# Two-layer network of mixers, feed-forward, routed experts and context streams

A Trainium2 kernel in Tile, and a series of changes to it. Each change is traced through the code, then its result is given.

The kernel runs two residual streams of 256 tokens by 1024 features, with mixers, a gated feed-forward and eight routed experts. Most weight products go through `mm3`, which adds three matmuls of high and low `F32R` parts into one PSUM accumulator, after `wparts` has loaded and split the weights. ScalarE and VectorE evacuate PSUM, apply activations and gates, and add into the residual tiles. Each stream is a Python generator wrapped in a `Task`; `use` selects the `Res` whose pools its tiles come from, and `weave` interleaves steps at the `yield` points. Dependencies between tile accesses and the release of pool slots order the instructions.

## The inputs

The reference program's inputs, by name, type and shape:

~~~text
x: float32 [1, 256, 1024]
c: float32 [1, 1024]
ada_w: float32 [2, 1024, 6144]
ada_b: float32 [2, 6144]
mix_norm_g: float32 [2, 1024]
ffn_norm_g: float32 [2, 1024]
w_in: float32 [2, 1024, 1792]
pool_w: float32 [2, 4, 64, 64]
pool_scale: float32 [2, 256]
conv_w: float32 [2, 31, 384]
conv_b: float32 [2, 384]
conv_ln_g: float32 [2, 384]
conv_ln_b: float32 [2, 384]
sgu_ln_g: float32 [2, 384]
sgu_ln_b: float32 [2, 384]
sgu_w: float32 [2, 6, 128, 128]
sgu_b: float32 [2, 6, 128]
w_out: float32 [2, 1024, 1024]
ffn_w_gate: float32 [1, 1024, 2816]
ffn_w_up: float32 [1, 1024, 2816]
ffn_w_down: float32 [1, 2816, 1024]
router_w: float32 [1, 1024, 8]
router_b: float32 [1, 8]
moe_w_gate: float32 [1, 8, 1024, 3584]
moe_w_up: float32 [1, 8, 1024, 3584]
moe_w_down: float32 [1, 8, 3584, 1024]
final_norm_g: float32 [1024]
c_2: float32 [1, 1024]
ctx_2: float32 [1, 256, 1024]
c_ctx_2: float32 [1024]
w_mod_2: float32 [2, 1024, 6144]
b_mod_2: float32 [2, 6144]
norm_g_2: float32 [2, 4, 1024]
w_in_2: float32 [2, 1024, 3584]
w_out_2: float32 [2, 1024, 1024]
hg_lb_logits_2: float32 [2, 2, 512]
hg_onorm_2: float32 [2, 128]
da_lambda_2: float32 [2, 4, 32]
da_subln_2: float32 [2, 64]
w_ffn_in_2: float32 [2, 1024, 5632]
w_ffn_out_2: float32 [2, 2816, 1024]
~~~

## The kernel

This version passes the check below. Parts that the changes do not touch are left out, as marked.

~~~python
import math
from contextlib import ExitStack
import numpy as np
import concourse.bass as bass
import concourse.tile as tile
from concourse import mybir
F32 = mybir.dt.float32
F32R = mybir.dt.float32r
I32 = mybir.dt.int32
U8 = mybir.dt.uint8
AF = mybir.ActivationFunctionType
ALU = mybir.AluOpType
AX = mybir.AxisListType
P = 128
D = 1024
T = 256
DEPTH = 2
EPS = 1e-6
CONV_K = 31
HALO = CONV_K // 2
KO = [0, 1, 5, 6, 7, 2, 3, 4]
KO2 = [6, 7, 4, 5, 0, 1, 2, 3]
LEVELS = [64, 32, 16, 8, 4, 2, 1]
N_EXP = 8
LB_LAYER = 1
W_BUFS, H_BUFS, S_BUFS = (4, 4), (4, 3), (12, 21, 6, 8)
K_BUFS, G_BUFS, M_BUFS, A_BUFS, T_BUFS = (4, 3), (3, 3), (8, 5), (2, 2), (2, 1, 1)
PP_SPEC = []
for _l in range(2):
    PP_SPEC += [(f"gm{_l}", 8), (f"gf{_l}", 8), (f"psc{_l}", 2), (f"cw{_l}", 93), (f"cb{_l}", 3),
                (f"clg{_l}", 3), (f"clb{_l}", 3), (f"sb{_l}", 6), (f"g0_{_l}", 8), (f"g2_{_l}", 8),
                (f"ab{_l}", 32), (f"mb{_l}", 32)]
PP_SPEC += [("c", 8), ("c2", 16), ("rw", 64)]
PP_OFF = {}
_o = 0
for _n, _w in PP_SPEC:
    PP_OFF[_n] = (_o, _w)
    _o += _w
PP_W = _o
CC_SPEC = [("ident", 128), ("ones", 128), ("tri", 128), ("iota", 128), ("rev8", 8), ("psum", 3), ("pick1", 4), ("pick2", 8)]
CC_OFF = {}
_o = 0
for _n, _w in CC_SPEC:
    CC_OFF[_n] = (_o, _w)
    _o += _w
CC_W = _o
LATE = mybir.DependencyInfo(mybir.DependencyClass.Sync, mybir.DependencyReason.DATA)
class Mods:
    pass
class Res:
    def __init__(self, w, h, a, aw, e, sc, t, s, st, sa, sb, k, g, m):
        self.w, self.h, self.a, self.aw, self.e, self.sc, self.t = w, h, a, aw, e, sc, t
        self.s, self.st, self.sa, self.sb, self.k, self.g, self.m = s, st, sa, sb, k, g, m
        self.sl = st
        self.i = {}
    def turn(self, kind):
        pools = getattr(self, kind)
        i = self.i.get(kind, 0)
        self.i[kind] = i + 1
        return pools[i % len(pools)]
class Task:
    def __init__(self, b, gen, res, key):
        self.b, self.gen, self.res, self.key, self.at = b, gen, res, key, None
    def step(self, n=1):
        for _ in range(n):
            self.b.use(self.res, self.key)
            self.at = next(self.gen, "end")
        return self.at
    def run(self, label="end"):
        while self.at != label and self.step() != label:
            pass
class Builder:
    def __init__(self, tc, A, out, es, taps=None):
        self.tc, self.nc, self.A, self.out = tc, tc.nc, A, out
        self.taps = taps or {}
        E = es.enter_context
        def pool(name, bufs, **kw):
            return E(tc.tile_pool(name=name, bufs=bufs, **kw))
        self.cp = pool("cp", 1)
        self.xp = pool("xp", 8)
        self.dp = pool("dp", 1, space=bass.MemoryType.DRAM)
        w = [pool(f"w{i}", n) for i, n in enumerate(W_BUFS)]
        h = [pool(f"h{i}", n) for i, n in enumerate(H_BUFS)]
        sp = [pool(f"s{i}", n) for i, n in enumerate(S_BUFS)]
        k = [pool(f"k{i}", n) for i, n in enumerate(K_BUFS)]
        g = [pool(f"g{i}", n) for i, n in enumerate(G_BUFS)]
        m = [pool(f"m{i}", n) for i, n in enumerate(M_BUFS)]
        a = [pool(f"a{i}", n, space=bass.MemoryType.PSUM) for i, n in enumerate(A_BUFS)]
        pt = [pool(f"t{i}", n, space=bass.MemoryType.PSUM) for i, n in enumerate(T_BUFS)]
        a0, a1, t0, t1, t2 = [a[0]], [a[1]], [pt[0]], [pt[1]], [pt[2]]
        s0, s1, s2, s3 = sp
        self.R0 = Res(w[:1], h[:1], a0, a0, a0, a0, t0, s0, s0, s2, s0, k[0], g[0], m[0])
        self.R1 = Res(w[1:], h[1:], a1, a1, a1, a1, t1 + t2, s1, s3, s1, s1, k[1], g[1], m[1])
        self.RF = Res(w[1:], h[1:], a1, a1, a1, a1, t1, s1, s1, s1, s1, k[1], g[1], m[1])
        self.RM = Res(w[:1], h[:1], t0, a0, a0, a0, t2, s3, s2, s2, s3, k[0], g[0], m[0])
        self.RN = Res(w, h, t0 + a1, a0, a0, a0, t2 + t1, s3, s2, s2, s3, k[0], g[0], m[0])
        self.RL = Res(w, h, a0, a0 + a1, a1, t1 + t2, t0, s1, s0, s2, s3, k[0], g[0], m[0])
        self.R1.sl = s1
        self.xpools = [s0, s1]
        self.R = self.R0
        self.n = 0
        self.mark = None
        self.key = None
        self.prio = {"lead": 0, "fill": 1000000}
    def use(self, res, key):
        if self.key is not None:
            self.prio[self.key] = self.tc.cur_priority
        self.R, self.key = res, key
        self.tc.cur_priority = self.prio[key]
    def tile(self, pool, cols, dt=F32):
        self.n += 1
        return pool.tile([P, cols], dt, tag=pool.name, name=f"{pool.name}t{self.n}")
    @staticmethod
    def shaped(v, shape):
        v = v[:, :int(np.prod(shape))]
        if len(shape) == 2:
            v = v.rearrange("p (a b) -> p a b", a=shape[0])
        elif len(shape) == 3:
            v = v.rearrange("p (a b c) -> p a b c", a=shape[0], b=shape[1])
        return v
    def s2(self, *shape, dt=F32, pool=None):
        return self.shaped(self.tile(pool or self.R.s, 512, dt), shape)
    def st(self, *shape, dt=F32):
        return self.s2(*shape, dt=dt, pool=self.R.st)
    def sa(self, *shape, dt=F32):
        return self.s2(*shape, dt=dt, pool=self.R.sa)
    def sb(self, *shape, dt=F32):
        return self.s2(*shape, dt=dt, pool=self.R.sb)
    def k2(self, *shape):
        return self.s2(*shape, pool=self.R.k)
    def g1(self, w=256, dt=F32):
        return self.tile(self.R.g, 256, dt)[:, :w]
    def m1(self, w, dt=F32):
        return self.tile(self.R.m, 16, dt)[:, :w]
    def acc(self, *shape, kind="a"):
        return self.shaped(self.tile(self.R.turn(kind), 512), shape)
    def tp(self, *shape):
        return self.shaped(self.tile(self.R.turn("t"), 512), shape)
    ms = tp
    def dram(self, rows, cols=512):
        self.n += 1
        return self.dp.tile([rows, cols], F32, tag=f"dt{self.n}", name=f"dt{self.n}")
    def pp(self, name):
        o, w = PP_OFF[name]
        return self.ppt[:, o:o + w]
    def cc(self, name):
        o, w = CC_OFF[name]
        return self.cct[:, o:o + w]
    def tap(self, name, ap):
        if name in self.taps:
            self.nc.sync.dma_start(self.taps[name], ap)
    def tapx(self, name, xs):
        for t in range(2):
            for n in range(2):
                self.tap(f"{name}_{t}_{n}", xs[t][n])
    def wtile(self):
        return self.tile(self.R.turn("w"), 1024)
    def wload(self, dram):
        kt, n = dram.shape[1], dram.shape[2]
        v = self.wtile()[:, :kt * n].rearrange("p (k n) -> p k n", k=kt)
        self.nc.sync.dma_start(v, dram)
        return v
    def htile(self):
        return self.tile(self.R.turn("h"), 1024, F32R)
    def wparts(self, dram):
        kt, n = dram.shape[1], dram.shape[2]
        st = max(1, 1024 // n)
        for k0 in range(0, kt, st):
            ks = min(st, kt - k0)
            src = self.wload(dram[:, k0:k0 + ks])
            h, l = (self.shaped(self.htile(), (ks, n)) for _ in range(2))
            self.split(h, l, src)
            yield k0, ks, h, l
    def mm3(self, ps, lh, ll, rh, rl, first, last, start=None):
        mm = self.nc.tensor.matmul
        before = self.mark
        skip = start is not None
        i = mm(ps, lh, rh, start=start if skip else first, stop=False, skip_group_check=skip)
        if first:
            self.mark = i
            if start is False:
                self.tc.add_manual_dep(i.ins, before.ins.name, LATE, reason="order of the starts in a bank")
        mm(ps, lh, rl, start=False, stop=False, skip_group_check=skip)
        mm(ps, ll, rh, start=False, stop=last, skip_group_check=skip)
    def late(self, dma):
        self.tc.add_manual_dep(dma.ins, self.mark.ins.name, LATE, reason="buffers of loads that could go far ahead")
    def half_rsqrt(self, h, w):
        V = self.nc.vector
        j = self.m1(w, I32)
        V.tensor_scalar(j, h.bitcast(I32), -0.5, float(0x5F3759DF - 0x400000 - 2 ** 31), op0=ALU.mult, op1=ALU.add)
        y = j.bitcast(F32)
        for _ in range(3):
            t, z = self.m1(w), self.m1(w)
            V.tensor_tensor(t, y, y, op=ALU.mult)
            V.tensor_tensor(t, t, h, op=ALU.mult)
            V.scalar_tensor_tensor(z, t, 1.5, y, op0=ALU.subtract, op1=ALU.mult)
            y = z
        return y
    def rsqrt(self, x, w, n):
        h = self.m1(w)
        self.nc.vector.tensor_scalar(h, x, 0.5 / n, 0.5 * EPS, op0=ALU.mult, op1=ALU.add)
        return self.half_rsqrt(h, w)
    def sumsq(self, x, out):
        j = self.st(512)
        self.nc.scalar.activation(j, x, AF.Square, scale=math.sqrt(0.5 / D), accum_out=out)
    def rstd(self, ss):
        h = self.m1(2)
        self.nc.vector.scalar_tensor_tensor(h, ss[:, 0], 0.5 * EPS, ss[:, 1], op0=ALU.add, op1=ALU.add)
        return self.half_rsqrt(h, 2)
    def rstd_rows(self, xs):
        ss = self.m1(4).rearrange("p (n t) -> p n t", n=2)
        for t in range(2):
            for n in range(2):
                self.sumsq(xs[t][n], ss[:, n, t:t + 1])
        return self.rstd(ss)
    def split(self, out_h, out_l, src):
        self.nc.scalar.copy(out_h, src)
        self.nc.vector.tensor_sub(out_l, src, out_h)
    def xnorm(self, xs, pool=None):
        r = self.rstd_rows(xs)
        xn = [[None, None], [None, None]]
# ... lines 222 to 229 left out
        return xn
    def affine_f32(self, ps, kp, Aff, Bff, pool=None):
        hf = self.s2(2, ps.shape[2], pool=pool or self.R.st)
        for q in range(2):
# ... lines 234 to 240 left out
        return hf
    def affine_split(self, ps, kp, Aff, Bff, pool=None):
        hf = self.affine_f32(ps, kp, Aff, Bff)
        w = ps.shape[2]
        hh, hl = self.s2(2, w, dt=F32R, pool=pool), self.s2(2, w, dt=F32R, pool=pool)
        self.split(hh, hl, hf)
        return hh, hl
    def norm_affine(self, xs, Aff, Bff):
        xn = self.xnorm(xs)
        idn = self.cc("ident")
        H = []
# ... lines 252 to 259 left out
        return H
    def Hk(self, H, k, sl=slice(0, 256)):
        hh, hl = H[k // 2]
        return hh[:, k % 2, sl], hl[:, k % 2, sl]
    def conds(self):
        self.ct = self.cp.tile([P, 8, 32], F32, name="conds")
        self.nc.vector.memset(self.ct, 0.0)
        for name, o, n in (("c2", 0, 2), ("c", 2, 1)):
            self.nc.scalar.activation(self.ct[:, :, o:o + n], self.pp(name).rearrange("p (k c) -> p k c", k=8), AF.Silu)
    def new_mods(self, ncond, bias):
# ... lines 270 to 275 left out
        m.pp = self.cp.tile([P, 4, 8, ncond], F32, name=f"modpp{self.n}")
        m.gates = {}
        return m
    def gemv_step(self, m, c, A, name, l, grow):
        b, r = divmod(c, 6)
        if r < 4:
            self.shift_scale(m, b, r, A[f"{name}_s"][l, b, r])
        else:
            self.gate_row(m, b, r - 4, A[f"{name}_g"][l, b, r - 4], A[f"{name}_b"][l:l + 1], grow)
# ... lines 285 to 301 left out
    def gate_row(self, m, b, half, w_dram, b_dram, grow):
        nc, nr = self.nc, m.nc
        V = nc.vector
# ... lines 305 to 326 left out
    def affine(self, m, which, i, gname):
        self.n += 1
        a = self.cp.tile([P, 8], F32, name=f"aff{self.n}")
        self.nc.vector.scalar_tensor_tensor(a, m.pp[:, 2 * which + 1, :, i], 1.0, self.pp(gname),
                                            op0=ALU.add, op1=ALU.mult)
        b = self.cp.tile([P, 8], F32, name=f"bff{self.n}")
        self.nc.vector.tensor_copy(b, m.pp[:, 2 * which, :, i])
        return a, b
    def proj(self, *a):
        for _ in self.proj_parts(*a):
            pass
    def proj_parts(self, H, w, n, evac, kind="a"):
        ps = [self.acc(n, kind=kind) for _ in range(2)]
        for pc in range(2):
            for k0, ks, h, l in self.wparts(w[:, pc * 4:pc * 4 + 4]):
                for t in range(2):
                    for j in range(ks):
                        k = pc * 4 + k0 + j
                        lh, ll = self.Hk(H, k, slice(t * 128, t * 128 + 128))
                        self.mm3(ps[t], lh, ll, h[:, j], l[:, j], k == 0, k == 7)
                yield
        for t in range(2):
            evac(t, ps[t])
    def glu_evac(self, ps, w=256):
        sg = self.g1()
        self.nc.scalar.activation(sg, ps[:, :256], AF.Silu)
        a = self.g1()
        self.nc.vector.tensor_mul(a, ps[:, 256:], sg)
        return a
    def ffn(self, H, gu, dn, nu, part, size=2):
        idn = self.cc("ident")
        act = {}
        secs = [range(u, min(nu, u + size)) for u in range(0, nu, size)]
        nsec = len(secs)
        def unit(u):
            ps = [self.acc(2, 256, kind="aw") for _ in range(2)]
            for pc in range(2):
                for k0, ks, h, l in self.wparts(gu[u][:, pc * 4:pc * 4 + 4]):
                    for j in range(ks):
                        k = pc * 4 + k0 + j
                        rh, rl = self.Hk(H, k)
                        for blk in range(4):
                            sl = slice(blk * 128, blk * 128 + 128)
                            self.mm3(ps[blk // 2][:, blk % 2], h[:, j, sl], l[:, j, sl], rh, rl, k == 0, k == 7,
                                     start=k == 0 and blk % 2 == 0)
            a = self.k2(2, 256)
            self.nc.scalar.activation(a, ps[0], AF.Silu)
            self.nc.vector.tensor_mul(a, ps[1], a)
            ah, al = self.sa(2, 256, dt=F32R), self.sa(2, 256, dt=F32R)
            self.split(ah, al, a)
            act[u] = (ah, al)
        def down(si, n):
            sec = secs[si]
            ka, kb = 2 * sec[0], 2 * sec[-1] + 2
            ps = [self.acc(512, kind="aw") for _ in range(2)]
            for k1 in range(ka, kb, 4):
                for k0, ks, h, l in self.wparts(dn[n, :, k1:min(kb, k1 + 4)]):
                    for t in range(2):
                        for j in range(ks):
                            k = k1 + k0 + j
                            ah, al = act[k // 2]
                            sl = slice(t * 128, t * 128 + 128)
                            self.mm3(ps[t], ah[:, k % 2, sl], al[:, k % 2, sl], h[:, j], l[:, j], k == ka, k == kb - 1)
            for t in range(2):
                part(si, nsec, t, n, ps[t])
        todo = [("u", u) for u in secs[0]]
        for si in range(nsec):
            nxt = list(secs[si + 1]) if si + 1 < nsec else []
            todo += [("u", u) for u in nxt[:1]] + [("d", (si, 0)), ("d", (si, 1))] + [("u", u) for u in nxt[1:]]
        for kind, i in todo:
            unit(i) if kind == "u" else down(*i)
            yield
    def wout(self, M, w, korder, done):
        for k in korder:
            if not isinstance(M[k], tuple):
# ... lines 402 to 404 left out
                self.split(h, lo, v)
                for q, j in enumerate(ks):
                    M[j] = (h[:, q], lo[:, q])
        for n in range(2):
            ps = [self.acc(512, kind="aw") for t in range(2)]
            for pc in range(2):
                for k0, ks, h, l in self.wparts(w[n, :, pc * 4:pc * 4 + 4]):
                    for t in range(2):
                        for j in range(ks):
                            i = pc * 4 + k0 + j
                            lh, ll = (x[:, t * 128:t * 128 + 128] for x in M[korder[i]])
                            self.mm3(ps[t], lh, ll, h[:, j], l[:, j], i == 0, i == 7)
            done(n, ps)
            yield
    def add_gated(self, xs, t, n, ps, G):
        V = self.nc.vector
        y = self.st(512)
        V.tensor_mul(y, ps, G)
        V.tensor_add(xs[t][n], y, xs[t][n])
    def mixer1(self, l, H, M):
        nc, A = self.nc, self.A
        V, S, idn = nc.vector, nc.scalar, self.cc("ident")
        mix = {}
        glu, gt = [], []
        for i in range(3):
            g = self.sa(288)
            nc.gpsimd.memset(g[:, 0:HALO], 0.0)
            nc.gpsimd.memset(g[:, HALO + T:2 * HALO + T], 0.0)
            gt.append(g)
        wa = A["win_a"][l]
        pool_a = []
        for i in range(4):
            ps = [self.acc(256) for _ in range(2)]
            for k0, ks, h, lw in self.wparts(wa[i]):
                for half in range(2):
                    for j in range(ks):
                        k = k0 + j
                        sl = slice(half * 128, half * 128 + 128)
                        if i < 3:
                            rh, rl = self.Hk(H, k)
                            self.mm3(ps[half], h[:, j, sl], lw[:, j, sl], rh, rl, k == 0, k == 7)
                        else:
                            lh, ll = self.Hk(H, k, sl)
                            self.mm3(ps[half], lh, ll, h[:, j], lw[:, j], k == 0, k == 7)
            if i < 3:
                sg = self.g1()
                S.activation(sg, ps[1], AF.Sigmoid)
                V.tensor_mul(gt[i][:, HALO:HALO + T], ps[0], sg)
            else:
                for t in range(2):
                    a = self.s2(256)
                    S.copy(a, ps[t])
                    pool_a.append(a)
            if i % 2:
                yield
            if i == 3:
                self.pooling(l, pool_a, mix)
        lng, lnb = self.k2(384), self.k2(384)
        nc.gpsimd.dma_start(lng, A["sgu_ln_g"][l:l + 1].to_broadcast([P, 384]))
        nc.gpsimd.dma_start(lnb, A["sgu_ln_b"][l:l + 1].to_broadcast([P, 384]))
        wb = A["win_b"][l]
        vln, us = [], []
        def v_evac(t, ps):
            st, mv = self.m1(6), self.m1(2)
            V.bn_stats(st, ps)
            V.bn_aggr(mv, st)
            r = self.rsqrt(mv[:, 1:2], 1, 1)
            x = self.s2(384)
            V.tensor_scalar(x, ps, mv[:, 0:1], r, op0=ALU.subtract, op1=ALU.mult)
            V.tensor_mul(x, x, lng)
            V.tensor_add(x, x, lnb)
            vln.append(x)
        def u_evac(t, ps):
            x = self.sa(384)
            S.copy(x, ps)
            us.append(x)
# ... lines 481 to 488 left out
        for t in range(2):
# ... lines 490 to 493 left out
            o = self.s2(384)
            sb = self.pp(f"sb{l}")
            for h in range(6):
                sl = slice(h * 64, h * 64 + 64)
                V.scalar_tensor_tensor(o[:, sl], pg[:, sl], sb[:, h:h + 1], us[t][:, sl], op0=ALU.add, op1=ALU.mult)
            outc.append(o)
        for c0, cn in ((0, 2), (2, 1)):
            ps = self.tp(cn, 256)
            for q in range(cn):
                for t in range(2):
                    nc.tensor.transpose(ps[:, q, t * 128:t * 128 + 128], outc[t][:, (c0 + q) * 128:(c0 + q + 1) * 128], idn)
            f = self.s2(cn, 256)
            S.copy(f, ps)
            for q in range(cn):
                mix[5 + c0 + q] = f
        yield
        cw, cb = self.pp(f"cw{l}"), self.pp(f"cb{l}")
        ys = []
        for i in range(3):
            y = self.g1()
            V.tensor_scalar(y, gt[i][:, 0:T], cw[:, i * 31:i * 31 + 1], cb[:, i:i + 1], op0=ALU.mult, op1=ALU.add)
            for j in range(1, CONV_K):
                V.scalar_tensor_tensor(y, gt[i][:, j:j + T], cw[:, i * 31 + j:i * 31 + j + 1], y,
                                       op0=ALU.mult, op1=ALU.add)
            ys.append(y)
        pt = [self.tp(384) for _ in range(2)]
        yn = []
        for t in range(2):
            for i in range(3):
                nc.tensor.transpose(pt[t][:, i * 128:i * 128 + 128], ys[i][:, t * 128:t * 128 + 128], idn)
            st, mv = self.m1(6), self.m1(2)
            V.bn_stats(st, pt[t])
            V.bn_aggr(mv, st)
            r = self.rsqrt(mv[:, 1:2], 1, 1)
            x = self.s2(384)
            V.tensor_scalar(x, pt[t], mv[:, 0:1], r, op0=ALU.subtract, op1=ALU.mult)
            yn.append(x)
        lg, lb = self.pp(f"clg{l}"), self.pp(f"clb{l}")
        for c0, cn in ((0, 2), (2, 1)):
            ps = self.tp(cn, 256)
            f = self.s2(cn, 256)
            for q in range(cn):
                i = c0 + q
                for t in range(2):
                    nc.tensor.transpose(ps[:, q, t * 128:t * 128 + 128], yn[t][:, i * 128:i * 128 + 128], idn)
                S.activation(f[:, q], ps[:, q], AF.Silu, bias=lb[:, i:i + 1], scale=lg[:, i:i + 1])
            ch, cl = self.s2(cn, 256, dt=F32R), self.s2(cn, 256, dt=F32R)
            self.split(ch, cl, f)
            for q in range(cn):
                mix[2 + c0 + q] = (ch[:, q], cl[:, q])
        M.update(mix)
        yield
    def pooling(self, l, pool_a, mix):
        nc, A = self.nc, self.A
        bands = [self.wload(A["bands"][:, t]) for t in range(2)]
        pw = self.k2(256)
        nc.gpsimd.dma_start(pw, A["pool_w"][l])
        psc = self.pp(f"psc{l}")
        o = self.s2(2, 256)
        for g2 in range(2):
            pd = self.tp(256)
            for gg in range(2):
                g = 2 * g2 + gg
                for t in range(2):
                    nc.tensor.matmul(pd[gg * 64:gg * 64 + 64], pool_a[t][:, g * 64:g * 64 + 64],
                                     bands[t][:, g], start=t == 0, stop=t == 1)
            df = self.g1()
            nc.scalar.copy(df, pd)
            po = self.tp(256)
            nc.tensor.matmul(po, pw[:, g2 * 128:g2 * 128 + 128], df, start=True, stop=True)
            nc.scalar.activation(o[:, g2], po, AF.Copy, scale=psc[:, g2:g2 + 1])
            mix[g2] = o
    def block1_mix(self, xs, m, l):
        a, b = self.affine(m, 0, 0, f"gm{l}")
        H = self.norm_affine(xs, a, b)
        self.M1 = M = {}
        yield
        yield from self.mixer1(l, H, M)
    def block1_out(self, xs, m, l):
        M = self.M1
        def done(n, ps):
            G = self.gate_bc(m, 2, 0, n)
            for t in range(2):
                self.add_gated(xs, t, n, ps[t], G)
        yield from self.wout(M, self.A["wout"][l], KO, done)
    def block1_ffn(self, xs, m):
        a, b = self.affine(m, 1, 0, "gf0")
        H = self.norm_affine(xs, a, b)
        yield
        G = [self.gate_bc(m, 5, 0, n) for n in range(2)]
        def part(si, nsec, t, n, ps):
            self.add_gated(xs, t, n, ps, G[n])
        yield from self.ffn(H, self.A["fgu"], self.A["fdn"], 11, part)
    def moe(self, xs, m):
# ... lines 588 to 609 left out
        def m28():
            return self.m1(16).rearrange("p (t e) -> p t e", t=2)
        def bc8(a):
            return a[:, :, None].to_broadcast([P, 2, 8])
# ... lines 614 to 638 left out
        cw = cp.tile([P, 2, 8], F32, name="cw")
        sel = cp.tile([P, 2, 8], F32, name="sel")
        pos = cp.tile([P, 2, 8], F32, name="pos")
# ... lines 642 to 659 left out
        cnt = cp.tile([P, 1], I32, name="cnt")
# ... lines 661 to 667 left out
        pos2 = cp.tile([P, 2, 8], F32, name="pos2")
# ... lines 669 to 676 left out
        for n in range(2):
            G = self.gate_bc(m, 5, 0, n)
# ... lines 679 to 681 left out
    def overflow(self, xn, Aff, Bff, pos, cw, y):
        nc, A = self.nc, self.A
        V, S, idn, iota = nc.vector, nc.scalar, self.cc("ident"), self.cc("iota")
        for e in range(8):
# ... lines 686 to 690 left out
            Xh, Xl = (self.shaped(self.tile(self.R.turn("w"), 1024, F32R), (8, 128)) for _ in range(2))
# ... lines 692 to 729 left out
    def scatter(self, pn, ws, yh, yl, DT, y, n):
        nc = self.nc
        nc.scalar.activation(yh, pn, AF.Copy, scale=ws)
        nc.vector.scalar_tensor_tensor(yl, pn, ws, yh, op0=ALU.mult, op1=ALU.subtract)
        for t in range(2):
            ps = self.ms(512)
            nc.tensor.matmul(ps, DT(t), yh, start=True, stop=False)
            nc.tensor.matmul(ps, DT(t), yl, start=False, stop=True)
            nc.vector.tensor_add(y[t][n], ps, y[t][n])
    def experts(self, xn, Aff, Bff, pos, cw, y):
# ... lines 740 to 742 left out
        def gather(pr):
# ... lines 744 to 748 left out
            X = []
# ... lines 750 to 761 left out
            DT = self.s2(2, 256, dt=F32R)
# ... lines 763 to 774 left out
        for e in range(8):
# ... lines 776 to 780 left out
            def unit(u):
                ps = self.acc(512)
                for pc in range(2):
                    for k0, ks, h, l in self.wparts(A["mgu"][e, u, :, pc * 4:pc * 4 + 4]):
                        for q in range(ks):
                            k = pc * 4 + k0 + q
                            lh, ll = self.Hk(X, k, sl)
                            self.mm3(ps, lh, ll, h[:, q], l[:, q], k == 0, k == 7)
                a = self.glu_evac(ps)
                if u % 2 == 0:
                    act[u // 2] = (self.sa(4, 128, dt=F32R), self.sa(4, 128, dt=F32R))
                ah, al = act[u // 2]
                pt = self.tp(2, 128)
                for q in range(2):
                    nc.tensor.transpose(pt[:, q], a[:, q * 128:q * 128 + 128], idn)
                o = 2 * (u % 2)
                self.split(ah[:, o:o + 2], al[:, o:o + 2], pt)
            def down(p):
                if not pn:
                    pn.extend(self.acc(512, kind="aw") for _ in range(2))
                ah, al = act[p]
                for k1 in (0, 2):
                    for q, _, h, l in self.wparts(A["mdn"][e, :, 4 * p + k1:4 * p + k1 + 2]):
                        k = k1 + q
                        for n in range(2):
                            ns = slice(n * 512, n * 512 + 512)
                            self.mm3(pn[n], ah[:, k], al[:, k], h[:, 0, ns], l[:, 0, ns],
                                     p == 0 and k == 0, p == 6 and k == 3)
            for p in range(7):
                if (e, p) == (1, 2):
                    yield "alone"
                unit(2 * p)
                yield
                if p:
                    down(p - 1)
                    yield
                unit(2 * p + 1)
                yield
                if p == 3 and j == 1 and e < 7:
                    nxt = gather(e // 2 + 1)
            down(6)
            for n in range(2):
                yh, yl = self.st(512, dt=F32R), self.st(512, dt=F32R)
                self.scatter(pn[n], ws[j], yh, yl, lambda t: DT[:, j, t * 128:t * 128 + 128], y, n)
            yield
    def setup(self):
        nc, A, cp = self.nc, self.A, self.cp
        self.ppt = cp.tile([P, PP_W], F32, name="ppt")
        nc.scalar.dma_start(self.ppt, A["ppk"])
        self.cct = cp.tile([P, CC_W], F32, name="cct")
        nc.scalar.dma_start(self.cct, A["ccst"])
        self.maskt = cp.tile([P, 7, P], U8, name="maskt")
        self.levt = cp.tile([P, 2, 9 * P], F32R, name="levt")
    def load_x(self, dram, late=False):
        xs = []
        for t in range(2):
# ... lines 837 to 845 left out
    def gemv_layer(self, *a):
        for c in range(12):
            self.gemv_step(a[0], c, *a[1:])
            yield
# ... lines 850 to 858 left out
        def task(gen, res, key="lead"):
            return Task(self, gen, res, key)
        def grow(l):
            def f(mi, half):
                i = 1 if mi == 2 else 3
                return A["norm_g"][l, i:i + 1, half * 512:half * 512 + 512]
            return f
# ... lines 866 to 873 left out
    def plan(self, xs, m, m2, sh, task, G0, G1, G2, G3):
        R0, R1, RM, RL = self.R0, self.R1, self.RM, self.RL
        def weave(t, *others, label="end"):
            while t.at != label and t.step() != label:
                for o, n in others:
                    o.step(n)
# ... lines 880 to 886 left out
        B = task(self.ctx_stream(m2, sh), R1, "fill")
# ... lines 888 to 913 left out
        C = task(self.ctx_keys(m2, sh), R1)
# ... lines 915 to 922 left out
    def first_end(self, xs):
        nc, V = self.nc, self.nc.vector
        r = self.rstd_rows(xs)
        for n in range(2):
            g = self.k2(512)
            nc.gpsimd.dma_start(g, self.A["final_g"][0:1, n * 512:n * 512 + 512].to_broadcast([P, 512]))
            for t in range(2):
                V.scalar_tensor_tensor(xs[t][n], xs[t][n], r[:, t:t + 1], g, op0=ALU.mult, op1=ALU.mult)
# ... lines 931 to 940 left out
    def ctx_stream(self, m2, sh):
        xc = self.load_x(self.A["ctx"])
        yield from self.stream2(xc, m2[0], 0, 1, sh[0], "ctx")
    def ctx_keys(self, m2, sh):
        a, b = self.affine(m2[1], 0, 1, "g0_1")
        H = self.norm_affine(self.xc, a, b)
        yield
        yield from self.mixer2(1, H, sh[1], None, "keys")
    def lat_stream(self, xs, m, l, sh):
        yield from self.stream2(xs, m, l, 0, sh, "lat")
    def gate_bc(self, m, mi, i, half):
        g = self.s2(512)
        self.late(self.nc.gpsimd.dma_start(g, m.gates[mi, half][i:i + 1].to_broadcast([P, 512])))
        return g
    def add_norm_gated(self, xs, yg, ss):
        r = self.rstd(ss)
        for t in range(2):
            for n in range(2):
                self.nc.vector.scalar_tensor_tensor(xs[t][n], yg[t][n], r[:, t:t + 1], xs[t][n], op0=ALU.mult, op1=ALU.add)
    def stream2(self, xs, m, l, i, shared, kind):
        A = self.A
        a, b = self.affine(m, 0, i, f"g0_{l}")
        H = self.norm_affine(xs, a, b)
        M = {}
# ... lines 965 to 970 left out
        def gated(t, n, y, G):
            self.sumsq(y, ss[:, n, t:t + 1])
            yg[t][n] = self.st(512)
            self.nc.vector.tensor_mul(yg[t][n], y, G)
        def done(n, ps):
            G = self.gate_bc(m, 2, i, n)
            for t in range(2):
                gated(t, n, ps[t], G)
            if n == 1:
                if kind == "ctx":
                    res[0] = self.xc = self.load_x(A["ctx"], late=True)
                self.add_norm_gated(res[0], yg, ss)
# ... lines 983 to 986 left out
        H = self.norm_affine(xs, a, b)
        ss = self.m1(4).rearrange("p (n t) -> p n t", n=2)
        ys = [[None, None], [None, None]]
        G = {}
# ... lines 991 to 1003 left out
    def transpose4(self, src, n, w=128):
        ps = self.tp(n, 128)
        for q in range(n):
            self.nc.tensor.transpose(ps[:w, q], src[:, q * w:q * w + w], self.cc("ident"))
        return ps
    def lower_bounds(self):
        nc = self.nc
        V, S = nc.vector, nc.scalar
# ... lines 1012 to 1027 left out
    def mixer2(self, l, H, sh, M, kind):
# ... lines 1029 to 1035 left out
        def chunk(c, evac):
            self.proj(H, w2[c], 512, evac)
# ... lines 1038 to 1055 left out
        def ev0(t, ps):
            x = self.s2(512)
            rot(x[:, 0:256], ps[:, 0:256], t)
            S.copy(x[:, 256:512], ps[:, 256:512])
            dq.append(x[:, 0:256])
            us.append(x[:, 256:512])
        def ev1(t, ps):
            x = self.s2(512)
            rot(x[:, 0:256], ps[:, 0:256], t)
            S.copy(x[:, 256:512], ps[:, 256:512])
            dk.append(x[:, 0:256])
            dv.append(x[:, 256:512])
        qT, v, gn = [], [], []
        def ev_q(t, ps):
            x = self.st(512)
            S.activation(x, ps, AF.Silu)
            pq = self.transpose4(x, 4)
            y = self.s2(4, 128)
            S.copy(y, pq)
            qT.append(y)
        def ev_v(t, ps):
            x = self.s2(512)
            S.copy(x, ps)
            v.append(x)
        def ev_g(t, ps):
            if t == 0:
                on.append(self.k2(128))
                nc.gpsimd.dma_start(on[0], A["onorm"][l:l + 1].to_broadcast([P, 128]))
            x = self.s2(4, 128)
            S.activation(x, ps.rearrange("p (a b) -> p a b", a=4), AF.Silu)
            V.tensor_mul(x, x, on[0][:, None, :].to_broadcast([P, 4, 128]))
            gn.append(x)
# ... lines 1088 to 1122 left out
        KT = []
# ... lines 1124 to 1157 left out
        def attention():
            vals = keys()
            qd = self.sb(2, 256)
            for t in range(2):
                ps = self.transpose4(dq[t], 2)
                S.copy(qd[:, :, t * 128:t * 128 + 128], ps)
            del dq[:], dk[:]
            return self.diff_attn(l, qd, KT, vals, M, 512 if lat else 256, lam_init)
# ... lines 1166 to 1172 left out
            def dense():
                for c, ev in ((3, ev_v), (4, ev_g)):
                    yield from self.proj_parts(H, w2[c], 512, ev)
                self.fourier(us, M)
                yield
# ... lines 1178 to 1213 left out
    def pat(self, d, i, n=1):
        return self.levt[:, d, i * P:(i + n) * P]
# ... lines 1216 to 1238 left out
    def rec_levels(self, lf, qT, kT, lat):
        nc = self.nc
        V, S = nc.vector, nc.scalar
        Sd, Lx, Rx, edge = [None, None], [None, None], [None, None], [None, None]
        for t in range(2):
# ... lines 1244 to 1264 left out
            for g in range(2):
                i0 = 0 if g == 0 else 4 + t
                names = LEVELS[:4] if g == 0 else ([0] + LEVELS[4:] if t == 0 else LEVELS[4:] + [0])
                E = []
# ... lines 1269 to 1282 left out
                for li, hb in enumerate(names):
                    L, R = self.st(4, 128), self.st(4, 128)
# ... lines 1285 to 1291 left out
                    def half(x, b):
                        return x.rearrange("p a (n b h) -> p a n b h", b=2, h=hb)[:, :, :, b]
# ... lines 1294 to 1311 left out
    def rec_out(self, qT, v, gn, sh, M, lat, parts):
        nc = self.nc
        V, S = nc.vector, nc.scalar
# ... lines 1315 to 1356 left out
        yield
    def transposed(self, ys, p0):
        ps = self.tp(2, 256)
        for q in range(2):
            for t in range(2):
                y = ys[t]
                src = y[:, p0 + q] if len(y.shape) == 3 else y[:, (p0 + q) * 128:(p0 + q + 1) * 128]
                self.nc.tensor.transpose(ps[:, q, t * 128:t * 128 + 128], src, self.cc("ident"))
        return ps
# ... lines 1366 to 1390 left out
    def diff_attn(self, l, qd, KT, vals, M, nk, lam_init):
        nc, A = self.nc, self.A
        V, S = nc.vector, nc.scalar
# ... lines 1394 to 1454 left out
def _kchunks(w, n):
    C = w.shape[1] // n
    return np.ascontiguousarray(w.reshape(8, P, C, n).transpose(2, 1, 0, 3))
def _level_patterns():
# ... lines 1459 to 1467 left out
    out = [f[0:4] + [fx0] + f[4:] + [fx1], b[0:4] + [bx0] + b[4:] + [bx1]]
    return np.ascontiguousarray(np.array(out, np.float32).transpose(2, 0, 1, 3).reshape(P, 2, 9 * P))
def _constants():
    c = {}
    cc = np.zeros((P, CC_W), np.float32)
    def put(name, a):
        o, w = CC_OFF[name]
        cc[:, o:o + w] = a
    put("ident", np.eye(P))
    put("ones", 1.0)
    put("tri", np.triu(np.ones((P, P)), 1))
    put("iota", np.arange(P)[None, :])
    put("rev8", 8 - np.arange(8)[None, :])
    e = np.eye(P).reshape(P, 4, 32)
    put("psum", e.sum(1)[:, :3])
    put("pick1", e[:, :, 2])
    put("pick2", e[:, :, :2].reshape(P, 8))
    c["ccst"] = cc
    c["levels"] = _level_patterns()
    masks = np.zeros((P, 7, P), np.float32)
    i = np.arange(P)
    for j, h in enumerate(LEVELS):
        masks[:, j] = (i[:, None] // (2 * h) == i // (2 * h)) & (i[:, None] // h != i // h)
    c["masks"] = masks
    tt = np.arange(T)
    ang = 2 * np.pi * (np.outer(tt, tt) % T) / T
    c["dft"] = np.ascontiguousarray(np.concatenate([np.cos(ang), np.sin(ang)], 1)).astype(np.float32)
    cc64 = np.arange(64)
    a64 = 2 * np.pi * (np.outer(cc64, cc64) % 64) / 64
    bd = np.zeros((P, 2, P))
    for o in (0, 64):
        bd[o:o + 64, 0, o:o + 64] = np.cos(a64) / 128.0
        bd[o:o + 64, 1, o:o + 64] = -np.sin(a64) / 128.0
    c["dft64"] = bd.astype(np.float32)
    inv = 1.0 / (np.float32(10000.0) ** (np.arange(0, 16, 2, dtype=np.float32) / np.float32(16)))
    rc = np.stack([tt // 64, tt % 64], -1).astype(np.float32)[:, :, None] * inv.astype(np.float32)
    cos, sin = np.cos(rc), np.sin(rc)
    ct = np.stack([cos, cos], 2).reshape(T, 32)
    st = np.stack([-sin, sin], 2).reshape(T, 32)
    c["rope"] = np.ascontiguousarray(np.concatenate([np.tile(ct, (1, 8)), np.tile(st, (1, 8))], 1)).astype(np.float32)
    bands = np.zeros((4, T, T))
    for g, w in enumerate((2, 4, 8, 16)):
        for t in range(T):
            lo, hi = max(0, t - w // 2), min(T, t + w // 2)
            bands[g, lo:hi, t] = 1.0 / (hi - lo)
            bands[g, t, t] -= 1.0
    c["bands"] = np.ascontiguousarray(bands.reshape(4, 2, P, T).transpose(2, 1, 0, 3)).astype(np.float32)
    return c
def _layouts(inp):
    a = {}
    f = {k: np.asarray(v) for k, v in inp.items()}
    a["x"] = np.ascontiguousarray(f["x"][0])
    ppk = np.zeros((P, PP_W), np.float32)
    def put(name, arr):
        o, w = PP_OFF[name]
        ppk[:, o:o + w] = arr
    def cols(v, k):
        return v.reshape(k, P).T
    for l in range(2):
        put(f"gm{l}", cols(f["mix_norm_g"][l], 8))
        put(f"gf{l}", cols(f["ffn_norm_g"][l], 8))
        put(f"psc{l}", cols(f["pool_scale"][l], 2))
        put(f"cw{l}", f["conv_w"][l].reshape(31, 3, P).transpose(2, 1, 0).reshape(P, 93))
        put(f"cb{l}", cols(f["conv_b"][l], 3))
        put(f"clg{l}", cols(f["conv_ln_g"][l], 3))
        put(f"clb{l}", cols(f["conv_ln_b"][l], 3))
        put(f"sb{l}", f["sgu_b"][l].T)
        put(f"g0_{l}", cols(f["norm_g_2"][l, 0], 8))
        put(f"g2_{l}", cols(f["norm_g_2"][l, 2], 8))
        shift_scale = [0, 1, 3, 4]
        put(f"ab{l}", cols(f["ada_b"][l].reshape(6, D)[shift_scale].reshape(-1), 32))
        put(f"mb{l}", cols(f["b_mod_2"][l].reshape(6, D)[shift_scale].reshape(-1), 32))
    put("c", cols(f["c"][0], 8))
    put("c2", np.stack([cols(f["c_2"][0], 8), cols(f["c_ctx_2"], 8)], -1).reshape(P, 16))
    put("rw", f["router_w"][0].reshape(8, P, 8).transpose(1, 0, 2).reshape(P, 64))
    a["ppk"] = ppk
    for name, w in (("ada", f["ada_w"]), ("mod", f["w_mod_2"])):
        w6 = w.reshape(2, 8, P, 2, 6, 4, P)
        a[f"{name}_s"] = np.ascontiguousarray(w6[:, :, :, :, :4].transpose(0, 3, 5, 2, 1, 4, 6)).reshape(2, 2, 4, P, 8, 512)
        wg = w6[:, :, :, :, 4:].reshape(2, 8, P, 2, 2, 2, 256)
        a[f"{name}_g"] = np.ascontiguousarray(wg.transpose(0, 3, 4, 5, 2, 1, 6))
    a["ada_b"] = f["ada_b"]
# ... lines 1550 to 1566 left out
    a["pool_w"] = pw
    def gu(wg, wu, n):
        return np.ascontiguousarray(np.concatenate([_kchunks(wg, 256), _kchunks(wu, 256)], axis=-1))
    def dn(wd):
        kt = wd.shape[0] // P
        return np.ascontiguousarray(wd.reshape(kt, P, 2, 512).transpose(2, 1, 0, 3))
# ... lines 1573 to 1595 left out
def _program(nc, shapes, taps=()):
    A = {}
    for name, (shape, dt) in shapes.items():
        A[name] = nc.dram_tensor(f"in_{name}_dram", shape, mybir.dt.from_np(dt), kind="ExternalInput").ap()
    out = nc.dram_tensor("out_0_dram", (T, D), F32, kind="ExternalOutput").ap()
    tp = {n: nc.dram_tensor(f"tap_{n}", s, F32, kind="ExternalOutput").ap() for n, s in taps}
# ... lines 1602 to 1606 left out
def kernel(**inputs):
    import concourse.bacc as bacc
    from concourse.bass_utils import run_bass_kernel_spmd as run
    a = _layouts(inputs)
    nc = bacc.Bacc("TRN2", target_bir_lowering=False, num_devices=1)
    _program(nc, {k: (v.shape, v.dtype) for k, v in a.items()})
    r = run(nc, [{f"in_{k}_dram": v for k, v in a.items()}], core_ids=[0])
    return r.results[0]["out_0_dram"].reshape(1, T, D)
~~~

## The check

Each version is built for the chip and then run in the instruction-level simulator with its race detector on. The run must end, and the outputs must be finite and agree with the reference within bounds. A version can fail by a data race (a PSUM bank conflict among them), a semaphore race, a deadlock, NaN or inf, wrong values, a read of memory that it has not written, or a refusal by the build. The simulator fills memory that was never written with NaN and refuses most reads of bytes that still belong to an earlier tile. Tile gives a tile its slot at its first write; tiles of one tag take their slots in the order in which the code first writes them, while other ready work may be reordered; a deadlock over slots is found when the kernel is built.

## Change 1, to the kernel above

This one passes the check and is taken as given; a later change starts from it.

~~~diff
--- before.py
+++ after.py
@@ -359,21 +359,14 @@
         secs = [range(u, min(nu, u + size)) for u in range(0, nu, size)]
         nsec = len(secs)
         def unit(u):
-            ps = [self.acc(2, 256, kind="aw") for _ in range(2)]
-            for pc in range(2):
-                for k0, ks, h, l in self.wparts(gu[u][:, pc * 4:pc * 4 + 4]):
-                    for j in range(ks):
-                        k = pc * 4 + k0 + j
-                        rh, rl = self.Hk(H, k)
-                        for blk in range(4):
-                            sl = slice(blk * 128, blk * 128 + 128)
-                            self.mm3(ps[blk // 2][:, blk % 2], h[:, j, sl], l[:, j, sl], rh, rl, k == 0, k == 7,
-                                     start=k == 0 and blk % 2 == 0)
-            a = self.k2(2, 256)
-            self.nc.scalar.activation(a, ps[0], AF.Silu)
-            self.nc.vector.tensor_mul(a, ps[1], a)
+            got = []
+            self.proj(H, gu[u], 512, lambda t, ps: got.append(self.glu_evac(ps)), "aw")
+            pt = self.tp(2, 256)
+            for t in range(2):
+                for q in range(2):
+                    self.nc.tensor.transpose(pt[:, q, t * 128:t * 128 + 128], got[t][:, q * 128:q * 128 + 128], idn)
             ah, al = self.sa(2, 256, dt=F32R), self.sa(2, 256, dt=F32R)
-            self.split(ah, al, a)
+            self.split(ah, al, pt)
             act[u] = (ah, al)
         def down(si, n):
             sec = secs[si]
@@ -807,7 +800,7 @@
                             self.mm3(pn[n], ah[:, k], al[:, k], h[:, 0, ns], l[:, 0, ns],
                                      p == 0 and k == 0, p == 6 and k == 3)
             for p in range(7):
-                if (e, p) == (1, 2):
+                if (e, p) == (1, 0):
                     yield "alone"
                 unit(2 * p)
                 yield
~~~

## Change 2, to the kernel above

~~~diff
--- before.py
+++ after.py
@@ -27,7 +27,7 @@
 K_BUFS, G_BUFS, M_BUFS, A_BUFS, T_BUFS = (4, 3), (3, 3), (8, 5), (2, 2), (2, 1, 1)
 PP_SPEC = []
 for _l in range(2):
-    PP_SPEC += [(f"gm{_l}", 8), (f"gf{_l}", 8), (f"psc{_l}", 2), (f"cw{_l}", 93), (f"cb{_l}", 3),
+    PP_SPEC += [(f"gm{_l}", 8), (f"gf{_l}", 8), (f"psc{_l}", 2), (f"cw{_l}", 96), (f"cb{_l}", 3),
                 (f"clg{_l}", 3), (f"clb{_l}", 3), (f"sb{_l}", 6), (f"g0_{_l}", 8), (f"g2_{_l}", 8),
                 (f"ab{_l}", 32), (f"mb{_l}", 32)]
 PP_SPEC += [("c", 8), ("c2", 16), ("rw", 64)]
@@ -37,7 +37,7 @@
     PP_OFF[_n] = (_o, _w)
     _o += _w
 PP_W = _o
-CC_SPEC = [("ident", 128), ("ones", 128), ("tri", 128), ("iota", 128), ("rev8", 8), ("psum", 3), ("pick1", 4), ("pick2", 8)]
+CC_SPEC = [("ident", 128), ("ones", 128), ("tri", 128), ("iota", 128), ("rev8", 8), ("psum", 32), ("pick1", 4), ("pick2", 8)]
 CC_OFF = {}
 _o = 0
 for _n, _w in CC_SPEC:
@@ -425,7 +425,8 @@
         nc, A = self.nc, self.A
         V, S, idn = nc.vector, nc.scalar, self.cc("ident")
         mix = {}
-        glu, gt = [], []
+        gt = []
+        glu = self.dram(384, 288)
         for i in range(3):
             g = self.sa(288)
             nc.gpsimd.memset(g[:, 0:HALO], 0.0)
@@ -450,6 +451,7 @@
                 sg = self.g1()
                 S.activation(sg, ps[1], AF.Sigmoid)
                 V.tensor_mul(gt[i][:, HALO:HALO + T], ps[0], sg)
+                nc.gpsimd.dma_start(glu[i * 128:i * 128 + 128], gt[i])
             else:
                 for t in range(2):
                     a = self.s2(256)
@@ -507,15 +509,7 @@
             for q in range(cn):
                 mix[5 + c0 + q] = f
         yield
-        cw, cb = self.pp(f"cw{l}"), self.pp(f"cb{l}")
-        ys = []
-        for i in range(3):
-            y = self.g1()
-            V.tensor_scalar(y, gt[i][:, 0:T], cw[:, i * 31:i * 31 + 1], cb[:, i:i + 1], op0=ALU.mult, op1=ALU.add)
-            for j in range(1, CONV_K):
-                V.scalar_tensor_tensor(y, gt[i][:, j:j + T], cw[:, i * 31 + j:i * 31 + j + 1], y,
-                                       op0=ALU.mult, op1=ALU.add)
-            ys.append(y)
+        ys = self.conv(l, glu)
         pt = [self.tp(384) for _ in range(2)]
         yn = []
         for t in range(2):
@@ -543,6 +537,32 @@
                 mix[2 + c0 + q] = (ch[:, q], cl[:, q])
         M.update(mix)
         yield
+    def conv(self, l, glu):
+        nc = self.nc
+        cw = self.pp(f"cw{l}").rearrange("p (q s) -> p q s", q=12)
+        cb = self.pp(f"cb{l}")
+        eye = self.cc("psum")[:, None, :].to_broadcast([P, 24, 32])
+        pa, pb = self.acc(2, 256), self.acc(256)
+        ps = [pa[:, 0], pa[:, 1], pb]
+        for q0 in range(0, 12, 3):
+            dg = self.tile(self.R.turn("h"), 1024)[:, :768].rearrange("p (a m) -> p a m", a=24)
+            f = cw[:, q0:q0 + 3].rearrange("p q s -> p (q s)")
+            nc.gpsimd.tensor_tensor(dg, eye, f[:, :, None].to_broadcast([P, 24, 32]), op=ALU.mult)
+            x = self.wtile()[:, :3 * (T + 7)].rearrange("p (q t) -> p q t", q=3)
+            for r in range(4):
+                nc.sync.dma_start(x[32 * r:32 * r + 32], glu[32 * q0:32 * q0 + 96, 8 * r:8 * r + T + 7]
+                                  .rearrange("(q c) t -> c q t", q=3))
+            for t in range(8):
+                for q in range(3):
+                    i, j = divmod(q0 + q, 4)
+                    nc.tensor.matmul(ps[i][32 * j:32 * j + 32], dg[:, 8 * q + t], x[:, q, t:t + T],
+                                     start=t == 0, stop=t == 7)
+        ys = []
+        for i in range(3):
+            y = self.g1()
+            nc.scalar.activation(y, ps[i], AF.Identity, bias=cb[:, i:i + 1])
+            ys.append(y)
+        return ys
     def pooling(self, l, pool_a, mix):
         nc, A = self.nc, self.A
         bands = [self.wload(A["bands"][:, t]) for t in range(2)]
@@ -1479,7 +1499,7 @@
     put("iota", np.arange(P)[None, :])
     put("rev8", 8 - np.arange(8)[None, :])
     e = np.eye(P).reshape(P, 4, 32)
-    put("psum", e.sum(1)[:, :3])
+    put("psum", e.sum(1))
     put("pick1", e[:, :, 2])
     put("pick2", e[:, :, :2].reshape(P, 8))
     c["ccst"] = cc
@@ -1527,7 +1547,8 @@
         put(f"gm{l}", cols(f["mix_norm_g"][l], 8))
         put(f"gf{l}", cols(f["ffn_norm_g"][l], 8))
         put(f"psc{l}", cols(f["pool_scale"][l], 2))
-        put(f"cw{l}", f["conv_w"][l].reshape(31, 3, P).transpose(2, 1, 0).reshape(P, 93))
+        taps = np.concatenate([f["conv_w"][l], np.zeros((1, 384), np.float32)]).reshape(4, 8, 12, 32)
+        put(f"cw{l}", taps.transpose(0, 3, 2, 1).reshape(P, 96))
         put(f"cb{l}", cols(f["conv_b"][l], 3))
         put(f"clg{l}", cols(f["conv_ln_g"][l], 3))
         put(f"clb{l}", cols(f["conv_ln_b"][l], 3))
~~~

The depthwise convolution moves from vector operations to matmuls in a new `conv`, which reads shifted copies of the gated input from the DRAM tile `glu`. Two things are to be checked: whether the groups in `pa[:, 0]` and `pa[:, 1]` are never open together in one quadrant, and whether all columns of `gt[i]` copied to `glu` have been written.

`pa` is one 512-column tile, so `pa[:, 0]` and `pa[:, 1]` share a bank, and `pb` has another. By `i, j = divmod(q0 + q, 4)`, the pass `q0 = 0` opens quadrants 0, 1 and 2 of `pa[:, 0]`. Pass 3 opens quadrant 3 of `pa[:, 0]` with 0 and 1 of `pa[:, 1]`; pass 6 opens 2 and 3 of `pa[:, 1]` with 0 of `pb`. Each group starts at `t == 0` and stops at `t == 7` of its own pass, and matmuls into one bank of one tile keep the order of the code, so no quadrant of the bank has two open groups.

`g = self.sa(288)` gives 288 columns. The memsets write 0 to 14 and, by `HALO + T:2 * HALO + T`, 271 to 285; `tensor_mul` writes 15 to 270. The new `nc.gpsimd.dma_start(glu[i * 128:i * 128 + 128], gt[i])` reads all 288, so columns 286 and 287 are read unwritten, before `conv` loads anything. On a chip column 287 is never loaded and 286 meets only the zero tap 31, so finite leftovers would vanish, while a NaN there would not.

Verdict: it reads memory that it has not written, or goes out of bounds.

Result: the version read memory that it had not written, or went out of bounds.

~~~text
RuntimeError: Attempt to read data for sbuf tensor s2t788_3363 (id: 593) accessed memory that's partially uninitialized
~~~

## Change 3, to the kernel above

~~~diff
--- before.py
+++ after.py
@@ -27,7 +27,7 @@
 K_BUFS, G_BUFS, M_BUFS, A_BUFS, T_BUFS = (4, 3), (3, 3), (8, 5), (2, 2), (2, 1, 1)
 PP_SPEC = []
 for _l in range(2):
-    PP_SPEC += [(f"gm{_l}", 8), (f"gf{_l}", 8), (f"psc{_l}", 2), (f"cw{_l}", 93), (f"cb{_l}", 3),
+    PP_SPEC += [(f"gm{_l}", 8), (f"gf{_l}", 8), (f"psc{_l}", 2), (f"cw{_l}", 96), (f"cb{_l}", 3),
                 (f"clg{_l}", 3), (f"clb{_l}", 3), (f"sb{_l}", 6), (f"g0_{_l}", 8), (f"g2_{_l}", 8),
                 (f"ab{_l}", 32), (f"mb{_l}", 32)]
 PP_SPEC += [("c", 8), ("c2", 16), ("rw", 64)]
@@ -37,7 +37,7 @@
     PP_OFF[_n] = (_o, _w)
     _o += _w
 PP_W = _o
-CC_SPEC = [("ident", 128), ("ones", 128), ("tri", 128), ("iota", 128), ("rev8", 8), ("psum", 3), ("pick1", 4), ("pick2", 8)]
+CC_SPEC = [("ident", 128), ("ones", 128), ("tri", 128), ("iota", 128), ("rev8", 8), ("psum", 32), ("pick1", 4), ("pick2", 8)]
 CC_OFF = {}
 _o = 0
 for _n, _w in CC_SPEC:
@@ -425,11 +425,12 @@
         nc, A = self.nc, self.A
         V, S, idn = nc.vector, nc.scalar, self.cc("ident")
         mix = {}
-        glu, gt = [], []
+        gt = []
+        glu = self.dram(384, 288)
         for i in range(3):
             g = self.sa(288)
             nc.gpsimd.memset(g[:, 0:HALO], 0.0)
-            nc.gpsimd.memset(g[:, HALO + T:2 * HALO + T], 0.0)
+            nc.gpsimd.memset(g[:, HALO + T:288], 0.0)
             gt.append(g)
         wa = A["win_a"][l]
         pool_a = []
@@ -450,6 +451,7 @@
                 sg = self.g1()
                 S.activation(sg, ps[1], AF.Sigmoid)
                 V.tensor_mul(gt[i][:, HALO:HALO + T], ps[0], sg)
+                nc.gpsimd.dma_start(glu[i * 128:i * 128 + 128], gt[i])
             else:
                 for t in range(2):
                     a = self.s2(256)
@@ -507,15 +509,7 @@
             for q in range(cn):
                 mix[5 + c0 + q] = f
         yield
-        cw, cb = self.pp(f"cw{l}"), self.pp(f"cb{l}")
-        ys = []
-        for i in range(3):
-            y = self.g1()
-            V.tensor_scalar(y, gt[i][:, 0:T], cw[:, i * 31:i * 31 + 1], cb[:, i:i + 1], op0=ALU.mult, op1=ALU.add)
-            for j in range(1, CONV_K):
-                V.scalar_tensor_tensor(y, gt[i][:, j:j + T], cw[:, i * 31 + j:i * 31 + j + 1], y,
-                                       op0=ALU.mult, op1=ALU.add)
-            ys.append(y)
+        ys = self.conv(l, glu)
         pt = [self.tp(384) for _ in range(2)]
         yn = []
         for t in range(2):
@@ -543,6 +537,32 @@
                 mix[2 + c0 + q] = (ch[:, q], cl[:, q])
         M.update(mix)
         yield
+    def conv(self, l, glu):
+        nc = self.nc
+        cw = self.pp(f"cw{l}").rearrange("p (q s) -> p q s", q=12)
+        cb = self.pp(f"cb{l}")
+        eye = self.cc("psum")[:, None, :].to_broadcast([P, 24, 32])
+        pa, pb = self.acc(2, 256), self.acc(256)
+        ps = [pa[:, 0], pa[:, 1], pb]
+        for q0 in range(0, 12, 3):
+            dg = self.tile(self.R.turn("h"), 1024)[:, :768].rearrange("p (a m) -> p a m", a=24)
+            f = cw[:, q0:q0 + 3].rearrange("p q s -> p (q s)")
+            nc.gpsimd.tensor_tensor(dg, eye, f[:, :, None].to_broadcast([P, 24, 32]), op=ALU.mult)
+            x = self.wtile()[:, :3 * (T + 7)].rearrange("p (q t) -> p q t", q=3)
+            for r in range(4):
+                nc.sync.dma_start(x[32 * r:32 * r + 32], glu[32 * q0:32 * q0 + 96, 8 * r:8 * r + T + 7]
+                                  .rearrange("(q c) t -> c q t", q=3))
+            for t in range(8):
+                for q in range(3):
+                    i, j = divmod(q0 + q, 4)
+                    nc.tensor.matmul(ps[i][32 * j:32 * j + 32], dg[:, 8 * q + t], x[:, q, t:t + T],
+                                     start=t == 0, stop=t == 7)
+        ys = []
+        for i in range(3):
+            y = self.g1()
+            nc.scalar.activation(y, ps[i], AF.Identity, bias=cb[:, i:i + 1])
+            ys.append(y)
+        return ys
     def pooling(self, l, pool_a, mix):
         nc, A = self.nc, self.A
         bands = [self.wload(A["bands"][:, t]) for t in range(2)]
@@ -1479,7 +1499,7 @@
     put("iota", np.arange(P)[None, :])
     put("rev8", 8 - np.arange(8)[None, :])
     e = np.eye(P).reshape(P, 4, 32)
-    put("psum", e.sum(1)[:, :3])
+    put("psum", e.sum(1))
     put("pick1", e[:, :, 2])
     put("pick2", e[:, :, :2].reshape(P, 8))
     c["ccst"] = cc
@@ -1527,7 +1547,8 @@
         put(f"gm{l}", cols(f["mix_norm_g"][l], 8))
         put(f"gf{l}", cols(f["ffn_norm_g"][l], 8))
         put(f"psc{l}", cols(f["pool_scale"][l], 2))
-        put(f"cw{l}", f["conv_w"][l].reshape(31, 3, P).transpose(2, 1, 0).reshape(P, 93))
+        taps = np.concatenate([f["conv_w"][l], np.zeros((1, 384), np.float32)]).reshape(4, 8, 12, 32)
+        put(f"cw{l}", taps.transpose(0, 3, 2, 1).reshape(P, 96))
         put(f"cb{l}", cols(f["conv_b"][l], 3))
         put(f"clg{l}", cols(f["conv_ln_g"][l], 3))
         put(f"clb{l}", cols(f["conv_ln_b"][l], 3))
~~~

The convolution becomes matmuls in a new `conv` fed through the DRAM tile `glu`, and the second memset of each `gt` tile runs to column 288. Two things are to be checked: whether the loads of `x` find the bytes of `glu` that each tap needs, and whether the groups sharing the bank of `pa` leave each other's written-bits intact.

Each `gt[i]` is written in columns 0 to 14 and 271 to 287 by the memsets and 15 to 270 by `tensor_mul`, all 288. Three copies of 128 rows then fill the 384 rows of `glu`, a tracked tile, so the loads wait for them. Passes `q0` of 0, 3, 6 and 9 load rows `32 * q0:32 * q0 + 96`; partition block `r` takes columns 8r to 8r + 262, ending at 286. The matmul of `t` reads `x[:, q, t:t + T]`, column 8r + t plus the token. The weights are laid out as partition 32r + c and column 8q + t, so tap 8r + t meets that column, and the appended tap 31 is zero.

Within a pass the three groups lie in different quadrants or banks: 0, 1, 2 of `pa[:, 0]`; then 3 of it with 0, 1 of `pa[:, 1]`; then 2, 3 with 0 of `pb`; then the rest of `pb`. The PSUM page of the Trainium skill says that a start clears bits only in the quadrants written and keeps data. Matmuls into one bank of one tile keep the order of the code, and here they share one row tile, so the passes keep that order there, and earlier sums are complete and survive.

Verdict: it passes the check.

Result: the version passed the check.

## Change 4, on top of change 3

~~~diff
--- before.py
+++ after.py
@@ -359,21 +359,14 @@
         secs = [range(u, min(nu, u + size)) for u in range(0, nu, size)]
         nsec = len(secs)
         def unit(u):
-            ps = [self.acc(2, 256, kind="aw") for _ in range(2)]
-            for pc in range(2):
-                for k0, ks, h, l in self.wparts(gu[u][:, pc * 4:pc * 4 + 4]):
-                    for j in range(ks):
-                        k = pc * 4 + k0 + j
-                        rh, rl = self.Hk(H, k)
-                        for blk in range(4):
-                            sl = slice(blk * 128, blk * 128 + 128)
-                            self.mm3(ps[blk // 2][:, blk % 2], h[:, j, sl], l[:, j, sl], rh, rl, k == 0, k == 7,
-                                     start=k == 0 and blk % 2 == 0)
-            a = self.k2(2, 256)
-            self.nc.scalar.activation(a, ps[0], AF.Silu)
-            self.nc.vector.tensor_mul(a, ps[1], a)
+            got = []
+            self.proj(H, gu[u], 512, lambda t, ps: got.append(self.glu_evac(ps)), "aw")
+            pt = self.tp(2, 256)
+            for t in range(2):
+                for q in range(2):
+                    self.nc.tensor.transpose(pt[:, q, t * 128:t * 128 + 128], got[t][:, q * 128:q * 128 + 128], idn)
             ah, al = self.sa(2, 256, dt=F32R), self.sa(2, 256, dt=F32R)
-            self.split(ah, al, a)
+            self.split(ah, al, pt)
             act[u] = (ah, al)
         def down(si, n):
             sec = secs[si]
~~~

The feed-forward `unit` is rewritten to call `proj` and `glu_evac` and to transpose the result into `pt`, while the experts still yield "alone" at `(1, 2)`. Two things are to be checked: whether the `g1`, `acc` and `tp` tiles get slots without a cycle among the streams woven up to that yield, and whether `split` leaves `ah` and `al` in the layout that `down` reads.

`proj` drains `proj_parts` in a plain loop, and `ffn` yields only after a whole `unit` or `down`, so no other stream's step falls inside `unit`. It takes two "aw" tiles, as many as the deleted lines took. `glu_evac` writes four `g1` tiles in the order `sg`, `a`, `sg`, `a` into pools of 3 slots; the first `sg` is last read by the `tensor_mul` that writes the first `a`, ahead of the fourth tile. `pt` needs one slot of a `t` pool and `split` reads it in the same step. The printed users of `g1` in `mixer1`, `pooling` and `experts` also finish with their tiles before yielding, so none holds a slot across the weave.

`got[t]` is 128 tokens by 256 features. Its block `q` is transposed to `pt[:, q, t * 128:t * 128 + 128]`, features by tokens. The PSUM page of the Trainium skill allows four transposes in one bank, since nothing accumulates. `split` keeps that shape, and `down` reads `ah[:, k % 2, sl]` with `k` = 2u + q.

Verdict: it passes the check.

Result: the version passed the check.

## Change 5, on top of change 1

~~~diff
--- before.py
+++ after.py
@@ -800,7 +800,7 @@
                             self.mm3(pn[n], ah[:, k], al[:, k], h[:, 0, ns], l[:, 0, ns],
                                      p == 0 and k == 0, p == 6 and k == 3)
             for p in range(7):
-                if (e, p) == (1, 0):
+                if (e, p) == (1, 2):
                     yield "alone"
                 unit(2 * p)
                 yield
~~~

The experts' yield of "alone" moves from `(1, 0)` to `(1, 2)`, with the feed-forward `unit` still using `proj`, `glu_evac` and transposes into `pt`. Two things are to be checked: whether the extra steps before "alone" leave every pool's slots free of a circular wait, and whether the steps taken still match what `plan` expects when it reaches that label.

For expert 1, `p = 0` yields after `unit(0)` and `unit(1)`, and `p = 1` after `unit(2)`, `down(0)` and `unit(3)`. The label now comes five yields later, at `(1, 2)`, where the kernel above, which passes, has it. The feed-forward yields once per entry of `todo` in either form of its `unit`, so steps interleave in that kernel's order. What differs from it lies inside one step: two "aw" tiles, the number the kernel above takes; four `g1` tiles in 3 slots, the first `sg` being finished before the fourth tile; and one `pt`, filled by transposes and read by `split`. These lifetimes close before the yield, so they hold no slot while another stream steps.

`Task.run`, which reaches "alone", tests `self.at` and `self.step()` against the label by its string and advances no other task. The loops over `e` and `p` reach `(1, 2)` exactly once. A task that has run out gets "end" from `next(self.gen, "end")`, so more steps cannot raise. At the label every task has taken the number of steps it takes in the kernel above.

Verdict: it passes the check.

Result: the version passed the check.
